# A change to a kernel

A Trainium2 kernel in raw Bass. Each change is traced through the code before it is run; then its result is given, and at the end why.

## The inputs

From the reference program:

~~~python
D_MODEL = 1024
BATCH = 1
SEQ = 1024
DEPTH = 1
A_HEADS = 4
A_QK_DIM = 64
A_WIDTH = A_HEADS * 2 * A_QK_DIM
Q_BLOCK = 128
N_BUCKETS = 32
MAX_DISTANCE = 128
B_HEADS = 4
B_HEAD_DIM = 64
B_WIDTH = B_HEADS * B_HEAD_DIM
B_DECAY_LORA = 64
B_AAA_LORA = 64
B_GATE_LORA = 128
B_LNX_EPS = 64e-5
C_GROUPS = 4
C_GROUP_DIM = 64
C_WIDTH = C_GROUPS * C_GROUP_DIM
CHUNK = 128
A_COLS = 3 * A_WIDTH
B_COLS = 3 * B_WIDTH + B_DECAY_LORA + B_AAA_LORA + B_GATE_LORA
C_COLS = 2 * C_WIDTH
IN_COLS = A_COLS + B_COLS + C_COLS
MIX_WIDTH = A_WIDTH + B_WIDTH + C_WIDTH
N_EXPERTS = 64
TOP_K = 8
N_GROUPS = 8
TOPK_GROUPS = 4
EXPERTS_PER_GROUP = N_EXPERTS // N_GROUPS
D_EXPERT = 256
D_SHARED = 256
ROUTED_SCALE = 2.5
EXPERT_BLOCK = 256
RMS_EPS = 1e-6
kernel_name = 'hybrid_diffattn_rwkv7_gmlp_moe_block'
~~~

The reference program's inputs, by name, type and shape:

~~~text
x: float32 [1, 1024, 1024]
c: float32 [1, 1024]
w_ada: float32 [1, 1024, 6144]
b_ada: float32 [1, 6144]
norm_pre_mix: float32 [1, 1024]
norm_post_mix: float32 [1, 1024]
norm_pre_ffn: float32 [1, 1024]
norm_post_ffn: float32 [1, 1024]
w_in: float32 [1, 1024, 3072]
w_out: float32 [1, 1024, 1024]
rel_bias_table: float32 [32, 4]
diff_lambda: float32 [1, 4, 64]
diff_subln: float32 [1, 128]
rwkv_mu: float32 [1, 1024]
rwkv_w0: float32 [1, 256]
rwkv_w2: float32 [1, 64, 256]
rwkv_a0: float32 [1, 256]
rwkv_a2: float32 [1, 64, 256]
rwkv_g2: float32 [1, 128, 256]
rwkv_k_k: float32 [1, 256]
rwkv_k_a: float32 [1, 256]
rwkv_r_k: float32 [1, 4, 64]
rwkv_lnx_g: float32 [1, 256]
rwkv_lnx_b: float32 [1, 256]
gmlp_ln_g: float32 [1, 256]
gmlp_ln_b: float32 [1, 256]
gmlp_w_s: float32 [1, 4, 128, 128]
gmlp_b_s: float32 [1, 4, 128]
router_w: float32 [1, 1024, 64]
router_bias: float32 [1, 64]
exp_w1: float32 [1, 64, 1024, 256]
exp_w3: float32 [1, 64, 1024, 256]
exp_w2: float32 [1, 64, 256, 1024]
shared_w1: float32 [1, 1024, 256]
shared_w3: float32 [1, 1024, 256]
shared_w2: float32 [1, 256, 1024]
~~~

## The kernel

This version passes the check below. Parts that the changes do not touch are left out, as marked.

~~~python
import concourse.bass as bass
from concourse import mybir
from contextlib import ExitStack
import math
import numpy as np
F32 = mybir.dt.float32
F32R = mybir.dt.float32r
ALU = mybir.AluOpType
ACT = mybir.ActivationFunctionType
AX = mybir.AxisListType
P = 128
D = 1024
S = 1024
NT = S // P
KC = D // P
BANK = 512
AH, AQK = 4, 64
# ... lines 18 to 22 left out
A_COLS, B_COLS = 3 * AW, 3 * BW + 64 + 64 + 128
# ... lines 24 to 31 left out
class Steps:
    def __init__(self, eng, sem):
        self.eng, self.sem, self.n = eng, sem, 0
# ... lines 35 to 38 left out
    def restart(self):
        self.eng.sem_inc(self.sem, 1)
        self.eng.sem_clear(self.sem)
        self.n = 0
def project(nc, io, dr, keep):
# ... lines 44 to 47 left out
    HALF = 2 * D
    GELU_AT = lambda t: 5 + 4 * t
    ADA_AT = [u for u in range(5, 6 * UNITS) if u % 5 in (0, 2, 4)][:2 * KC]
    with ExitStack() as ctx:
        sb = lambda n, s, dt=F32: ctx.enter_context(nc.sbuf_tensor(n, s, dt))
        spent = keep["spent"]
        def sem(n):
            spent.append(ctx.enter_context(nc.semaphore(n)))
            return spent[-1]
        hT = [sb(f"hT_{n}", [P, KC, S], F32R) for n in ("high", "low")]
        hT_at = (nc.sbuf_base + 31) // 32 * 32 - 2 * KC * S * 4
        w_at = hT_at + 2 * KC * S * 4
        w_raw = [sb(f"w_raw{j}", [P, KC, BANK]) for j in range(2)]
        w_high = [sb(f"w_in_high{j}", [P, KC, BANK], F32R) for j in range(2)]
        w_low = [nc.alloc_sbuf_tensor_at(f"w_in_low{j}", [P, KC, BANK], F32R, offset=w_at + j * KC * BANK * 4) for j in range(2)]
        acc = [sb(f"ada_sum{j}", [P, HALF]) for j in range(2)]
# ... lines 64 to 77 left out
        ada_first = [nc.alloc_sbuf_tensor_at(f"w_ada{n}", [P, HALF], F32, offset=hT_at + n * HALF * 4) for n in range(KC)]
# ... lines 79 to 83 left out
        table_b = nc.alloc_sbuf_tensor_at("table_b", [N_BUCKETS + 1, AH, P], F32, offset=BIAS_AT)
        oh = nc.alloc_sbuf_tensor_at("onehot", [N_BUCKETS + 1, 3 * P], F32, offset=flat_at)
        table = nc.alloc_sbuf_tensor_at("table", [N_BUCKETS + 1, AH], F32, offset=flat_at + 3 * P * 4)
        full = [acc[0][:, n * BANK:(n + 1) * BANK] for n in (2, 3, 0, 1)]
        h_bank = lambda b, k: bank[6 + k % 2] if b and k >= 4 else bank[4 + k % 4]
        bias_rows = acc[0][:, 0:AH * 3 * P].rearrange("p (h n) -> p h n", h=AH)
# ... lines 90 to 100 left out
        x_rstd, xn_ready, x_mm, hT_high, hT_low = sem("x_rstd"), [sem(f"xn_ready{b}") for b in range(2)], sem("x_mm"), sem("hT_high_done"), sem("hT_low_done")
# ... lines 102 to 116 left out
        def _(sp):
# ... lines 118 to 146 left out
            sp.wait_ge(x_mm, 2 * KC)
# ... lines 148 to 166 left out
            for h in range(AH):
                src = bass.AP(by_dist.tensor, h * P * 3 * P + P - 1, [[3 * P - 1, P], [1, 2 * P]])
# ... lines 169 to 175 left out
        def _(pool):
# ... lines 177 to 189 left out
            pool.wait_ge(x_mm, KC)
# ... lines 191 to 200 left out
        def _(act):
# ... lines 202 to 205 left out
            def split(g, i):
                act.wait_ge(w_in[g % 2][i], g // 2 * 16 + 16)
                act.copy(w_high[g % 2][:, pieces[i], :], w_raw[g % 2][:, pieces[i], :]).then_inc(high_done, 1)
            def x_squares(t):
                act.wait_ge(x_in[t], 16)
                step.then(act.activation(acc[1][:, 0:D], x[t], ACT.Square, accum_out=xs[:, 0, t:t + 1]))
# ... lines 212 to 223 left out
            for b in range(2):
                for k in range(KC):
                    if b == 0:
                        act.wait_ge(mod_ready, 1 + k // 4)
                    act.wait_ge(x_mm, b * KC + k + 1)
# ... lines 229 to 282 left out
        def _(dve):
# ... lines 284 to 297 left out
            def ada_add(part, k, src):
                a = acc[part % 2][:]
# ... lines 300 to 305 left out
            def ada_first_add(n, cs, k):
                a, src = acc[0][:, cs], ada_first[k][:, cs]
# ... lines 308 to 314 left out
            def low(g, i):
                dve.wait_ge(high_done, g * 4 + i + 1)
                tt(w_low[g % 2][:, pieces[i], :], w_raw[g % 2][:, pieces[i], :], w_high[g % 2][:, pieces[i], :], ALU.subtract).then_inc(low_done, 1)
# ... lines 318 to 434 left out
        def _(pe):
# ... lines 436 to 439 left out
            def first_column_sums(part, ps):
                for n in range((part.stop - part.start) // P):
                    at = part.start + n * P
                    q = mm(ps[:, n:n + 1], acc[0][:, at:at + P], one[:], start=True, stop=True)
                q.then_inc(ada_mm, 1)
            def column_sums(part, ps, at):
                pe.wait_ge(ada_sum, part * KC)
                for n in range(2 * KC):
                    q = mm(ps[:, at + n:at + n + 1], acc[part % 2][:, n * P:(n + 1) * P], one[:], start=True, stop=True)
                q.then_inc(ada_mm, 1)
            def transpose_x(b, k):
# ... lines 451 to 455 left out
                q.then_inc(x_mm, 1)
# ... lines 457 to 464 left out
            def unit_step(u, k):
                g, n = u // UNITS, u % UNITS
                w = (w_high[g % 2], w_low[g % 2])
# ... lines 468 to 507 left out
                t, at = divmod(u + 1 - GELU_AT(0), 4)
                if 1 <= t <= NT and at == 0:
                    if t == 1:
                        pe.wait_ge(wsT_done, 1)
                    pe.wait_ge(v_ready, t)
                    if t > 1:
                        pe.wait_ge(yc_ready, t - 1)
                    for c in range(CG):
                        q = mm(ps_s[:, c * CD:(c + 1) * CD], w_sT[:, c, :], z[:, t - 1, CW + c * CD:CW + (c + 1) * CD], start=True, stop=True)
                    q.then_inc(sv_mm, 1)
                if u == 3 * UNITS - 1:
                    column_sums(1, ps_m, 0)
                if u == 5 * UNITS - 1:
                    column_sums(2, ps_m, 2 * KC)
                if u == 5 * UNITS + 3:
                    pe.wait_ge(mod_ready, 3)
                    pe.transpose(ps_m[0:4 * KC, P:2 * P], mod[:], ident[:]).then_inc(mod_T, 1)
                if 5 * UNITS <= u < 5 * UNITS + AH:
                    h = u - 5 * UNITS
                    if h == 0:
                        pe.wait_ge(table_done, 2)
                        pe.wait_ge(yc_ready, NT)
                    else:
                        pe.wait_ge(bias_rows_ready, h)
                    mm(ps_s[:, 0:3 * P], table_b[:, h, :], oh[:], start=True, stop=True).then_inc(bias_mm, 1)
def load_exp_and_ln(nc, act):
    act.add_instruction(mybir.InstLoadActFuncSet(act_func_set_id=EXP_AND_LN, name=nc.get_next_instruction_name(),
                                                 engine=mybir.EngineType.Activation))
def attend(nc, io, dr, keep):
    with ExitStack() as ctx:
        sb = lambda n, s: ctx.enter_context(nc.sbuf_tensor(n, s, F32))
        cleared, keep["spent"] = keep["spent"], []
        spent = keep["spent"]
        def sem(n):
            spent.append(ctx.enter_context(nc.semaphore(n)))
            return spent[-1]
        ident, qT, kT, v, bias = keep["ident"], keep["qT"], keep["kT"], keep["v"], keep["bias"]
        lp, lam = sb("lambda_par", [P, 4, AQK]), sb("lambda", [P, 4])
        gain = sb("subln", [P, 2 * AQK])
        p = [[sb(f"p{b}{m}", [P, (S, S // 2)[b]]) for m in range(2)] for b in range(2)]
        attn = [sb(f"attn{b}", [P, (S, S // 2)[b]]) for b in range(2)]
        aT = [sb(f"attnT{b}", [P, (NT, NT // 2)[b], P]) for b in range(2)]
# ... lines 550 to 555 stand in the diff
        ps_t, ps_o = (ctx.enter_context(nc.psum_tensor(n, [P, BANK], F32)) for n in ("ps_attnT", "ps_o"))
        consts_in, lam_dot, lam_exp, dve_step, act_step = (sem(n) for n in (
            "att_consts_in", "lam_dot", "lam_exp", "att_dve_step", "att_act_step"))
# ... lines 559 to 564 stand in the diff
        N = len(ITEMS)
        halves = lambda n: [(a, min(a + 4, n + 1)) for a in range(0, n + 1, 4)]
        halves_to = lambda i: sum(len(halves(n)) for _, n in ITEMS[:i])
        block = ctx.enter_context(nc.Block())
        @block.gpsimd
        def _(pool):
            for s in cleared:
                pool.sem_clear(s)
        @block.sync
        def _(sp):
            sp.dma_start(lp[:], io["diff_lambda"].rearrange("l a b -> l (a b)").partition_broadcast(P)).then_inc(consts_in, 16)
            sp.dma_start(gain[:], io["diff_subln"][0:1, :].partition_broadcast(P)).then_inc(consts_in, 16)
# ... lines 577 to 588 stand in the diff
            step = Steps(act, act_step)
            def exponentials(i):
                L = (ITEMS[i][1] + 1) * P
                act.wait_ge(s_max, i + 1)
                if i >= 2:
                    act.wait_ge(a_ready, i - 1)
                for m in range(2):
                    q = act.activation(p[i % 2][m][:, 0:L], ps_s[i % 2][:, m, 0:L], ACT.Exp, bias=st[i % 4][:, m:m + 1],
                                       accum_out=st[i % 4][:, 2 + m:3 + m])
                q.then_inc(s_exp, 1)
            def copy_half(i, x):
                a, z = halves(ITEMS[i][1])[x]
                act.wait_ge(t_mm, halves_to(i) + x + 1)
                if i >= 2:
                    act.wait_ge(o_mm, i - 1)
                act.copy(aT[i % 2][:, a:z, :], ps_t[:, 0:(z - a) * P].rearrange("p (a n) -> p a n", n=P)).then_inc(t_read, 1)
            def stats(i):
                s = st[i % 4]
                act.wait_ge(o_mm, i + 1)
                act.activation(s[:, 5:6], s[:, 2:3], ACT.Square, scale=math.sqrt(RMS_EPS))
                step.then(act.activation(junk[:], ps_o[:, 0:P], ACT.Square, accum_out=s[:, 8:9]))
                step.then(act.activation(s[:, 9:10], s[:, 8:9], ACT.Ln, scale=1.0 / P, bias=s[:, 5:6]))
                act.activation(s[:, 10:11], s[:, 9:10], ACT.Exp, scale=-0.5).then_inc(o_rstd, 1)
            for r in range(N + 3):
                if 2 <= r < N + 2:
                    copy_half(r - 2, 0)
                if r >= 3:
                    stats(r - 3)
                if 2 <= r < N + 2 and ITEMS[r - 2][1] >= 4:
                    copy_half(r - 2, 1)
                if r < N:
                    exponentials(r)
                if r == 0:
                    act.wait_ge(lam_dot, 1)
                    act.activation(lam[:, 2:4], lam[:, 0:2], ACT.Exp).then_inc(lam_exp, 1)
        @block.vector
# ... lines 625 to 630 stand in the diff
                h, n = ITEMS[i]
                L = (n + 1) * P
                w = min(L, 2 * P)
                dve.wait_ge(s_mm, i + 1)
                if i >= 4:
                    dve.wait_ge(o_ready, i - 3)
                near = ps_s[i % 2][:, :, L - w:L]
                step.then(tt(near, near, bias[:, h, 2 * P - w:2 * P].unsqueeze(1).to_broadcast([P, 2, w]), ALU.add))
                dve.tensor_reduce(st[i % 4][:, 0:2], ps_s[i % 2][:, :, 0:L], AX.X, ALU.max, negate=True).then_inc(s_max, 1)
            def lambdas():
                dve.wait_ge(consts_in, 32)
                step.then(tt(lp[:, 0, :], lp[:, 0, :], lp[:, 1, :], ALU.mult))
                step.then(tt(lp[:, 2, :], lp[:, 2, :], lp[:, 3, :], ALU.mult))
                step.then(dve.tensor_reduce(lam[:, 0:1], lp[:, 0, :], AX.X, ALU.add))
                dve.tensor_reduce(lam[:, 1:2], lp[:, 2, :], AX.X, ALU.add).then_inc(lam_dot, 1)
                step.then(ts(gain[:], gain[:], 1.0 - LAMBDA_INIT, None, ALU.mult))
                dve.wait_ge(lam_exp, 1)
                step.then(tt(lam[:, 0:1], lam[:, 3:4], lam[:, 2:3], ALU.subtract))
                step.then(ts(lam[:, 0:1], lam[:, 0:1], -LAMBDA_INIT, None, ALU.add))
            def combine(i):
                L, s, a = (ITEMS[i][1] + 1) * P, st[i % 4], attn[i % 2]
                dve.wait_ge(s_exp, i + 1)
                if i >= 2:
                    dve.wait_ge(t_mm, halves_to(i - 1))
                step.then(dve.reciprocal(s[:, 4:5], s[:, 3:4]))
                step.then(stt(s[:, 4:5], s[:, 2:3], lam[:, 0:1], s[:, 4:5], ALU.mult, ALU.mult))
                stt(a[:, 0:L], p[i % 2][1][:, 0:L], s[:, 4:5], p[i % 2][0][:, 0:L], ALU.mult, ALU.add).then_inc(a_ready, 1)
            def normed(i):
                dve.wait_ge(o_rstd, i + 1)
                if i >= 2:
                    dve.wait_ge(o_out[i % 2], 16 * (i // 2))
                stt(o[i % 2][:], ps_o[:, 0:P], st[i % 4][:, 10:11], gain[:], ALU.mult, ALU.mult).then_inc(o_ready, 1)
            for r in range(N + 3):
                if r < N:
                    row_max(r)
                if r == 0:
                    lambdas()
                if r >= 3:
                    normed(r - 3)
                if 1 <= r <= N:
                    combine(r - 1)
        @block.tensor
# ... lines 673 to 712 left out
class Chunk:
    def __init__(self, sb, j):
# ... lines 715 to 725 left out
        self.ys, self.yq, self.yo = f("y", BW), f("y_sq", BW), f("y_out", BW)
# ... lines 727 to 737 left out
def rwkv(nc, io, dr, keep):
    HALF = math.exp(-0.5)
    with ExitStack() as ctx:
        sb = lambda n, s: ctx.enter_context(nc.sbuf_tensor(n, s, F32))
        cleared, keep["spent"] = keep["spent"], []
        spent = keep["spent"]
        def sem(n):
            spent.append(ctx.enter_context(nc.semaphore(n)))
            return spent[-1]
# ... lines 747 to 763 left out
        y_out = [sem(f"y_out{j}") for j in range(2)]
# ... lines 765 to 772 left out
        ta_mm, taT_ready, U_mm, U_ready, state_mm, state_ready, Y_mm, y_copy, y_var, y_rstd, y_ready = (sem(n) for n in (
            "ta_mm", "taT_ready", "U_mm", "U_ready", "state_mm", "state_ready", "Y_mm", "y_copy", "y_var", "y_rstd", "y_ready"))
# ... lines 775 to 791 left out
        at_mm = lambda c, k, e: (c * 7 + k) * 2 + e + 1
# ... lines 793 to 799 left out
        def _(sp):
            sp.wait_ge(keep["rwkv_in"], 16 * 14)
            sp.sem_inc(ready, 1)
            def store(c):
                sp.wait_ge(y_ready, c + 1)
                sp.dma_start(dr["ymix"][c * P:(c + 1) * P, AW:AW + BW], chunk[c % 2].yo[:]).then_inc(y_out[c % 2], 16)
# ... lines 806 to 808 left out
            for t in range(2):
                sp.wait_ge(y_out[t], 16)
# ... lines 811 to 814 left out
            for j in range(2):
                sp.wait_ge(y_out[j], 16 * NT // 2)
        @block.gpsimd
        def _(pool):
# ... lines 819 to 832 left out
            def bonus_value(c):
                w = chunk[c % 2]
                pool.wait_ge(bonus, c + 1)
                if c >= 2:
                    pool.wait_ge(y_ready, c - 1)
# ... lines 838 to 849 left out
        def _(act):
# ... lines 851 to 856 left out
            def copy_pow(c, k, e):
                dst = (pow2, pow4, pow8, None, pow2, pow4)[k]
                act.wait_ge(inv_mm, at_mm(c, k, e))
# ... lines 860 to 887 left out
            def copy_y(c):
                act.wait_ge(Y_mm, c + 1)
                if c >= 2:
                    act.wait_ge(y_ready, c - 1)
# ... lines 892 to 921 left out
            def copy_gate(c):
                act.wait_ge(lora_mm, c + 1)
                if c >= 6:
                    act.wait_ge(y_ready, c - 5)
# ... lines 926 to 989 left out
        def _(dve):
# ... lines 991 to 998 left out
            dve.sem_inc(state_ready, 1)
            dve.wait_ge(ready, 1)
            def add(c, k, e):
                w = chunk[c % 2]
                dst, src = (w.inv[:, heads(e), :], sums(e)) if k < 4 else (rhs_half(w, e), rhs_sums(e))
                dve.wait_ge(inv_mm, at_mm(c, k, e))
# ... lines 1005 to 1100 left out
            def y_final(c):
# ... lines 1102 to 1106 left out
                if c >= 2:
                    dve.wait_ge(y_out[c % 2], c // 2 * 16)
                tt(w.yo[:], w.ys[:], w.vb[:], ALU.add).then_inc(y_ready, 1)
# ... lines 1110 to 1385 left out
BLOCKS = E + (S * TOP_K - E) // P
# ... lines 1387 to 1391 left out
SLOTS_AT = 20640
XG_AT = [118944, 118944 + 4352, 165536, 165536 + 4352]
LISTS = S // P
# ... lines 1395 to 1412 left out
def norm_route_experts(nc, io, dr, keep, out):
    with ExitStack() as ctx:
        ends = {}
        def sb(n, s, dt=F32):
            made = ctx.enter_context(nc.sbuf_tensor(n, s, dt))
            ends[n] = nc.sbuf_base
            return made
        sem = lambda n: ctx.enter_context(nc.semaphore(n))
# ... lines 1421 to 1428 left out
        slot1_at = keep["parts_at"] + KC * D * 4
        post, scale, shift = (nc.alloc_sbuf_tensor_at(n, [P, D], F32, offset=slot1_at + j * D * 4) for j, n in enumerate(("post_scale", "scale2", "shift2")))
        e_bias = sb("router_bias", [P, E])
        ones, strict, before = sb("ones", [P, P]), sb("strict", [P, P]), sb("group_before", [P, NG, NG])
# ... lines 1433 to 1440 left out
        part = lambda n, s, offset: nc.alloc_sbuf_tensor_at(n, s, F32R, offset=offset)
        row_at = lambda n: ends[n] - D * 4
        w_out_s = [part("w_out_high", [P, KC, D], keep["parts_at"]), part("w_out_low", [P, KC, D], W_OUT_AT)]
# ... lines 1444 to 1448 left out
        cnt, more, nblk, end, ind, nbc = sb("counts", [E, 1]), sb("more", [E, 8]), sb("n_blocks", [E, 1]), sb("end", [E, 1]), sb("ended", [E, NB]), sb("nbc", [E, P])
# ... lines 1450 to 1452 left out
        consts_in, weights_in, zero_done, zero_out, dve_step, act_step = (sem(n) for n in (
            "r_consts_in", "r_weights_in", "r_zero_done", "r_zero_out", "r_dve_step", "r_act_step"))
        x_in, x2_out, h2_out = ([sem(f"{n}{j}") for j in range(2)] for n in ("r_x_in", "x2_out", "h2_out"))
        ym_in, acc_out, idx, idx_ready = keep["ym_in"], keep["acc_out"], keep["idx"], keep["idx_ready"]
        yT_high, yT_low, wo_high, wo_low, ws_high, ws_low, h2T_cast, h2T_low = (sem(n) for n in (
            "r_yT_high", "r_yT_low", "r_wo_high", "r_wo_low", "r_ws_high", "r_ws_low", "r_h2T_high", "r_h2T_low"))
        half_mm, yT_mm, proj_mm, up_mm, hT_mm, pos_mm, route_mm, aT_mm, down_mm = (sem(n) for n in (
# ... lines 1460 to 1481 left out
        def _(sp):
# ... lines 1483 to 1499 left out
            sp.wait_ge(zero_done, 1)
            sp.dma_start(dr["h2"][S:S + P, 0:D], lane[0].ysh[:]).then_inc(zero_out, 16)
            sp.dma_start(dr["h2"][S:S + P, D:], lane[0].ysh[:, 0:E]).then_inc(zero_out, 16)
            sp.dma_start(dr["acc"][S:S + P, :], lane[0].ysh[:]).then_inc(zero_out, 16)
            sp.dma_start(dr["lists"], io["c_lists"]).then_inc(lists_in, 16)
            for r in range(-1, NT + 2):
# ... lines 1506 to 1527 left out
                if r >= 2:
                    t = r - 2
                    sp.wait_ge(ysh_done, 2 * t + 2)
                    sp.dma_start(dr["acc"][rows(t), :], lane[t % 2].ysh[:]).then_inc(acc_out[t % 2], 16)
            for landed in (*x2_out, *h2_out):
                sp.wait_ge(landed, nth(NT))
            sp.wait_ge(zero_out, 48)
# ... lines 1535 to 1538 left out
        def _(pool):
# ... lines 1540 to 1544 left out
            for t in range(NT):
                w = lane[t % 2]
                pool.wait_ge(pos_done, t + 1)
                for n in range(TOP_K):
                    pool.indirect_dma_start(flat, bass.IndirectOffsetOnAxis(ap=w.dest[:, n:n + 1], axis=0), ids[:, t:t + 1], None).then_inc(lists_out[t % 2], 16)
# ... lines 1550 to 1554 left out
            pool.indirect_dma_start(list_rows[:], None, dr["lists"], bass.IndirectOffsetOnAxis(ap=row[:], axis=0)).then_inc(rows_in, 16)
# ... lines 1556 to 1561 left out
            for n in range(4):
                pool.wait_ge(idx_ready, n + 1)
                pool.indirect_dma_start(keep["xg"][n][:], None, dr["h2"], bass.IndirectOffsetOnAxis(ap=idx[n][:, 1:2], axis=0),
                                         bounds_check=S - 1, oob_is_err=False).then_inc(xg_in[n], 16)
            stage["gpsimd"](pool)
        @block.scalar
        def _(act):
# ... lines 1569 to 1593 left out
            def h_copy(t):
                w = lane[t % 2]
                act.wait_ge(hT_mm, t + 1)
                if t >= 2:
                    act.wait_ge(up_mm, t - 1)
# ... lines 1599 to 1613 left out
            def shared_out(t):
                w = lane[t % 2]
                if t == 0:
                    act.wait_ge(zero_out, 48)
# ... lines 1618 to 1622 left out
            def split_first():
                act.wait_ge(w13_in[0], 64)
                for which, k in PIECES:
                    act.copy(stage["w13_s"][0][0][:, which, k], stage["w13"][:, 0, which, k]).then_inc(stage["w_high"], 1)
# ... lines 1627 to 1672 left out
        def _(dve):
            step = Steps(dve, dve_step)
            tt, ts, stt = dve.tensor_tensor, dve.tensor_scalar, dve.scalar_tensor_tensor
            dve.memset(lane[0].ysh[:], 0.0).then_inc(zero_done, 1)
# ... lines 1677 to 1713 left out
            def shared_arg(t):
                w = lane[t % 2]
                dve.wait_ge(up_mm, t + 1)
# ... lines 1717 to 1802 left out
            def first_rows():
                dve.wait_ge(rows_T, 1)
                step.then(dve.tensor_copy(lists[:, 0:P], ps_c[:, 0:P]))
                for j in range(1, 4):
                    dve.tensor_copy(idx[j][:, 1:2], lists[:, j:j + 1]).then_inc(idx_ready, 1)
            def first_row():
                dve.wait_ge(first_in, 16)
                dve.tensor_copy(idx[0][:, 1:2], first[:]).then_inc(idx_ready, 1)
            def split_first(pieces):
                for n in pieces:
                    which, k = PIECES[n]
                    dve.wait_ge(stage["w_high"], n + 1)
                    tt(stage["w13_s"][0][1][:, which, k], stage["w13"][:, 0, which, k], stage["w13_s"][0][0][:, which, k],
                       ALU.subtract).then_inc(stage["w_low"], 1)
# ... lines 1817 to 1893 left out
        def _(pe):
# ... lines 1895 to 1938 left out
            def up(t, steps):
# ... lines 1940 to 1952 left out
                if steps[-1] == KC - 1:
                    q.then_inc(up_mm, 1)
# ... lines 1955 to 2034 left out
            mm(ps_b[:, 2 * E + 1:2 * E + 2], ind[:, 0:P], nblk[:], start=True, stop=True)
            mm(ps_a[:, NB:2 * NB], slot_step[:], ind[:], start=True, stop=True).then_inc(sched_mm, 1)
            transpose_act(NT - 2)
            down(NT - 2)
            transpose_act(NT - 1)
            down(NT - 1)
            pe.wait_ge(rows_in, 16)
            pe.transpose(ps_c[:, 0:P], list_rows[:], ident[:]).then_inc(rows_T, 1)
            stage["tensor"](pe)
def experts(nc, io, dr, keep, out, ctx):
    DE = D + E
    sem = lambda n: ctx.enter_context(nc.semaphore(n))
    ident, tab, lists, tab_done, x2_out = keep["ident"], keep["tab"], keep["list_ids"], keep["tab_done"], keep["x2_out"]
    raw = keep["w_experts"]
    w13 = raw[:, :, 0:2 * KC * F].rearrange("p s (a k f) -> p s a k f", a=2, k=KC)
    w2 = raw[:, :, 2 * KC * F:].rearrange("p s (k d) -> p s k d", k=FC)
    def at(n, s, offset, dt=F32):
        return nc.alloc_sbuf_tensor_at(n, s, dt, offset=offset)
    idx, xg, acc_out = keep["idx"], keep["xg"], keep["acc_out"]
    row = DE * 4
    xg01, xg23 = XG_AT[0], XG_AT[2]
    w2_s = [keep["w2_high"], at("w2_low", [P, FC, D], xg01 + 2 * row, F32R)]
    sg = at("act", [P, F], xg01 + 2 * row + 4 * BANK * 4)
    y1_at = xg01 + 2 * row + 4 * BANK * 4 + F * 4
    half1 = y1_at + 2 * D * 4
    small = xg23 + 2 * row + 5 * D * 4
    w13_at = W_OUT_AT - P * 4
    xT = [at("xT_high", [P, KC, P], y1_at + D * 4, F32R), at("xT_low", [P, KC, P], small - D * 4, F32R)]
    w13_s = [[at(f"w13_{n}0", [P, 2, KC, F], w13_at + j * 4 * D * 4, F32R) for j, n in enumerate(("high", "low"))],
             [at("w13_high1", [P, 2, KC, F], half1, F32R), at("w13_low1", [P, 2, KC, F], xg23 + 2 * row, F32R)]]
    y = [at("y_rows0", [P, D], half1 + 4 * D * 4), at("y_rows1", [P, D], y1_at)]
    assert half1 + 5 * D * 4 <= xg23
    aT_s = [at("actT_high", [P, FC, P], w13_at + 8 * D * 4, F32R), keep["actT_low"]]
    wslot = [at(f"slot_w{j}", [P, 1], small + j * 32) for j in range(4)]
    assert small + 4 * 32 <= w13_at and w13_at + 8 * D * 4 + FC * P * 4 < 224 * 1024
    banks = keep["rbank"]
    k8 = lambda x: x.rearrange("p b (k n) -> p (b k) n", k=KC // 2)
    ps_x, ps_y, ps_h = banks[:, 0:2, :], banks[:, 2:4, :], banks[:, 4, :]
    ps_a = banks[:, 5, 0:FC * P].rearrange("p (k n) -> p k n", k=FC)
    list_turns = lists[:, 0:NB // 4 * 4].rearrange("p (n c) -> p c n", c=4)
    held = sem("held")
    w13_in, w2_in = keep["w13_in"], keep["w2_in"]
    w13_ready, w2_ready = sem("w13_ready"), sem("w2_ready")
# ... lines 2078 to 2093 stand in the diff
        return eng.value_load(tab[0:1, ENDS + E - 1:ENDS + E], min_val=E, max_val=BLOCKS)
    def expert_of(eng, n):
        return eng.value_load(tab[0:1, bass.ds(n, 1)], min_val=0, max_val=E - 1)
    def slot_of(eng, n):
        return eng.value_load(tab[0:1, bass.ds(n + NB, 1)], min_val=0, max_val=SLOTS - 1)
    def sync(sp):
        def load(e, s, turn, after):
            if after is not None:
                sp.wait_ge(w_low, sp.value_load(tab[0:1, bass.ds(after + ENDS4, 1)], min_val=4, max_val=4 * BLOCKS))
            if after is not None or s >= PREFETCHED:
                load_up(sp, io, keep, e, s)
            if after is not None or s:
                before = (s - 1) % SLOTS
                sp.wait_ge(w2_in[before], turn * 32 + (32 if s else 0))
                sp.sem_inc(w2_ready, 1)
            if after is not None:
                sp.wait_ge(d_low, sp.value_load(tab[0:1, bass.ds(after + ENDS, 1)], min_val=1, max_val=BLOCKS))
            if after is not None or s >= PREFETCHED:
                load_down(sp, io, keep, e, s)
            sp.wait_ge(w13_in[s], turn * 64 + 64)
            sp.sem_inc(w13_ready, 1)
        for s in range(SLOTS):
            load(s, s, 0, None)
        sp.wait_ge(tab_done, 1)
        with sp.Fori(1, E // SLOTS) as i:
            for s in range(SLOTS):
                load(i * SLOTS + s, s, i, i * SLOTS + s - SLOTS)
        sp.wait_ge(w2_in[SLOTS - 1], E // SLOTS * 32)
        sp.sem_inc(w2_ready, 1)
        for half in range(2):
            sp.wait_ge(w_low, sp.value_load(tab[0:1, ENDS4 + E - SLOTS + 1 + half:ENDS4 + E - SLOTS + 2 + half], min_val=4, max_val=4 * BLOCKS))
            for t in range(4 * half, 4 * half + 4):
# ... lines 2126 to 2134 stand in the diff
        sp.wait_ge(outs, 16 * NT)
# ... lines 2136 to 2142 stand in the diff
            pool.indirect_dma_start(xg[j][:], None, dr["h2"], bass.IndirectOffsetOnAxis(ap=idx[j][:, 1:2], axis=0),
                                     bounds_check=S - 1, oob_is_err=False).then_inc(xg_in[j], 16)
        for j in range(2):
            pool.wait_ge(acc_out[j], 8 * NT)
        with pool.Fori(0, TURNS) as i:
            with pool.If(nb > i * 4):
                for j in range(4):
                    b = i * 4 + j
# ... lines 2151 to 2163 stand in the diff
        def x_copy(n, j):
            act.wait_ge(x_mm, n + 1)
            act.copy(xT[0][:], k8(ps_x)).then_inc(x_copied, 1)
            act.copy(wslot[j][:], xg[j][:, bass.ds(expert_of(act, n) + D, 1)]).then_inc(xw_ready, 1)
        def split(n, par, which):
            e, w = expert_of(act, n), slot_of(act, n)
            act.wait_ge(w13_ready, e + 1)
            for a in which:
                act.copy(w13_s[par][0][:, a], w13[:, bass.ds(w, 1), a].squeeze(1)).then_inc(w_high, 2)
        def down_operands(n):
            act.wait_ge(at_mm, n + 1)
            act.copy(aT_s[0][:], ps_a).then_inc(aT_high, 1)
            e, w = expert_of(act, n), slot_of(act, n)
            act.wait_ge(w2_ready, e + 1)
            act.wait_ge(dn_mm, n + 1)
            act.copy(w2_s[0][:], w2[:, bass.ds(w, 1)].squeeze(1)).then_inc(d_high, 1)
        def silu(n):
            act.wait_ge(up_mm, n + 1)
            act.activation(sg[:], ps_h[:, 0:F], ACT.Silu).then_inc(silu_done, 1)
        def y_copy(n, j):
            act.wait_ge(y_free, n + 3)
            act.wait_ge(dn_mm, n + 2)
            act.copy(y[j % 2][:].rearrange("p (b n) -> p b n", b=2), ps_y).then_inc(y_ready, 1)
        x_copy(0, 0)
        act.wait_ge(x2_out[1], 8 * NT)
        split(1, 1, range(2))
        act.wait_ge(acc_out[0], 8 * NT)
        silu(0)
        x_copy(1, 1)
        split(2, 0, range(1))
        act.wait_ge(acc_out[1], 8 * NT)
        with act.Fori(0, TURNS) as i:
            with act.If(nb > i * 4):
                for j in range(4):
                    b = i * 4 + j
                    down_operands(b)
                    y_copy(b - 1, (j + 3) % 4)
                    split(b + 2, j % 2, range(1, 2))
                    act.wait_ge(act_ready, b + 1)
                    silu(b + 1)
                    x_copy(b + 2, (j + 2) % 4)
                    split(b + 3, (j + 1) % 2, range(1))
        y_copy((nb + 3) // 4 * 4 - 1, 3)
        load_exp_and_ln(nc, act)
# ... lines 2208 to 2214 stand in the diff
    def vector(dve):
        dve.wait_ge(tab_done, 1)
        nb = n_blocks(dve)
        def indices(i, j):
            dve.wait_ge(y_free, i * 4 + j + 1)
            dve.tensor_copy(idx[j][:], list_turns[:, j, bass.ds(i, 2)]).then_inc(idx_ready, 1)
        def split_rest(n, par, which):
            w = slot_of(dve, n)
            for a in which:
                dve.wait_ge(w_high, n * 4 + 2 * a + 2)
                dve.tensor_tensor(w13_s[par][1][:, a], w13[:, bass.ds(w, 1), a].squeeze(1), w13_s[par][0][:, a],
                                  ALU.subtract).then_inc(w_low, 2)
        def act_rest(n):
            dve.wait_ge(aT_high, n + 1)
            dve.tensor_tensor(aT_s[1][:], ps_a, aT_s[0][:], ALU.subtract).then_inc(aT_ready, 1)
        def down_rest(n):
            w = slot_of(dve, n)
            dve.wait_ge(d_high, n + 1)
            dve.tensor_tensor(w2_s[1][:], w2[:, bass.ds(w, 1)].squeeze(1), w2_s[0][:], ALU.subtract).then_inc(d_low, 1)
        def x_rest(n):
            dve.wait_ge(x_copied, n + 1)
            dve.tensor_tensor(xT[1][:], k8(ps_x), xT[0][:], ALU.subtract).then_inc(x_low, 1)
        def activate(n, j):
            dve.wait_ge(silu_done, n + 1)
            dve.wait_ge(xw_ready, n + 1)
            dve.scalar_tensor_tensor(sg[:], sg[:], wslot[j][:], ps_h[:, F:2 * F], ALU.mult, ALU.mult).then_inc(act_ready, 1)
        x_rest(0)
        split_rest(1, 1, range(2))
        activate(0, 0)
        x_rest(1)
        with dve.Fori(0, TURNS) as i:
            with dve.If(nb > i * 4):
                for j in range(4):
                    b = i * 4 + j
                    split_rest(b + 2, j % 2, range(1))
                    act_rest(b)
                    indices(i, j)
                    down_rest(b)
                    split_rest(b + 2, j % 2, range(1, 2))
                    activate(b + 1, (j + 1) % 4)
                    x_rest(b + 2)
        dve.wait_ge(y_ready, (nb + 3) // 4 * 4 + 1)
# ... lines 2257 to 2262 stand in the diff
            if t + 1 < NT:
                times_post(t + 1)
            dve.wait_ge(keep["x2_in"][t // 4], 64)
            dve.wait_ge(posted, t + 1)
            dve.wait_ge(f_rstd, t + 1)
            dve.scalar_tensor_tensor(x2[t], acc_post[t][:], f_st[:, t, 2:3], x2[t], ALU.mult, ALU.add).then_inc(sums, 1)
    def tensor(pe):
        pe.wait_ge(tab_done, 1)
        nb = n_blocks(pe)
        pe.sem_inc(dn_mm, 1)
        def x_transpose(n, j, turn):
            pe.wait_ge(xg_in[j], turn * 16 + 16)
            for k in range(KC):
                q = pe.transpose(ps_x[:, k // 4, (k % 4) * P:(k % 4 + 1) * P], xg[j][:, 0:D].rearrange("p (c k) -> p k c", k=KC)[:, k, :], ident[:])
            q.then_inc(x_mm, 1)
        def up(n, par):
            pe.wait_ge(x_copied, n + 1)
            pe.wait_ge(w_high, n * 4 + 4)
            up_pass(n, par, 0, 0)
            pe.wait_ge(w_low, n * 4 + 4)
            up_pass(n, par, 0, 1)
            pe.wait_ge(x_low, n + 1)
            up_pass(n, par, 1, 0).then_inc(up_mm, 1)
        def up_pass(n, par, a, z):
            for k in range(KC):
                q = pe.matmul(ps_h.rearrange("p (a n) -> p a n", a=2), xT[a][:, k, :], w13_s[par][z][:, :, k, :],
                              start=(k + a + z == 0), stop=(k == KC - 1 and a == 1))
            return q
        def down(n):
            pe.wait_ge(y_ready, n + 1)
            pe.wait_ge(d_high, n + 1)
            down_pass(0, 0)
            pe.wait_ge(aT_ready, n + 1)
            down_pass(1, 0)
            pe.wait_ge(d_low, n + 1)
            down_pass(0, 1).then_inc(dn_mm, 1)
        def down_pass(a, z):
            for half in range(2):
                for k in range(FC):
                    q = pe.matmul(ps_y[:, half, :], aT_s[a][:, k, :], w2_s[z][:, k, half * BANK:(half + 1) * BANK],
                                  start=(k + a + z == 0), stop=(k == FC - 1 and z == 1))
            return q
# ... lines 2305 to 2308 left out
        with pe.Fori(0, TURNS) as i:
            with pe.If(nb > i * 4):
                for j in range(4):
                    b = i * 4 + j
                    pe.wait_ge(act_ready, b + 1)
                    for k in range(FC):
                        q = pe.transpose(ps_a[:, k, :], sg[:].rearrange("p (c k) -> p k c", k=FC)[:, k, :], ident[:])
                    q.then_inc(at_mm, 1)
# ... lines 2317 to 2319 left out
    return {"sync": sync, "gpsimd": gpsimd, "scalar": scalar, "vector": vector, "tensor": tensor,
            "w13_s": w13_s, "w13": w13, "w_high": w_high, "w_low": w_low}
def load_up(eng, io, keep, e, s):
    w13 = keep["w_experts"][:, s, 0:2 * KC * F].rearrange("p (a k f) -> p a k f", a=2, k=KC)
    for which, name in enumerate(("exp_w1", "exp_w3")):
        view = io[name][0].rearrange("e (p k) f -> e p k f", p=P)[bass.ds(e, 1)].squeeze(0)
# ... lines 2326 to 2328 left out
def load_down(eng, io, keep, e, s):
    w2 = keep["w_experts"][:, s, 2 * KC * F:].rearrange("p (k d) -> p k d", k=FC)
    view = io["exp_w2"][0].rearrange("e (p k) d -> e p k d", p=P)[bass.ds(e, 1)].squeeze(0)
# ... lines 2332 to 2338 left out
def constants():
# ... lines 2340 to 2349 left out
    return {
# ... lines 2351 to 2359 left out
        "c_thresholds": f(np.broadcast_to([-1] + [P * n for n in range(1, S // P)], (E, 8))),
# ... lines 2361 to 2365 left out
        "c_empty": f(S + np.arange(P)[:, None]),
        "c_lists": f(np.broadcast_to(S + np.arange(P)[None, :], (E * LISTS + 1, P))),
        "c_list_at": f(np.arange(E)[None, :] * S + 1),
        "c_halves": f(-math.exp(-0.5) * np.concatenate([s < SUB, s >= SUB], 1)),
    }
def build(nc, io, out, dr):
    with ExitStack() as ctx:
        sb = lambda n, s: ctx.enter_context(nc.sbuf_tensor(n, s, F32))
        w2_high = ctx.enter_context(nc.sbuf_tensor("w2_high", [P, FC, D], F32R))
        keep = {"spent": [], "w2_high": w2_high, "ident": sb("ident", [P, P])}
# ... lines 2376 to 2378 left out
        with ExitStack() as qkv:
            for n, s in (("qT", [P, AH, S]), ("kT", [P, AH, S]), ("v", [P, NT, AW])):
                keep[n] = qkv.enter_context(nc.sbuf_tensor(n, s, F32))
            keep["bias"] = nc.alloc_sbuf_tensor_at("bias", [P, AH, 2 * P], F32, offset=BIAS_AT)
# ... lines 2383 to 2385 left out
            for n, s in (("wa0", [P, 2 * BW]), ("k_k", [P, BW]), ("k_a", [P, BW]), ("r_k", [P, BW]), ("lnx_g", [P, BW]),
                         ("lnx_b", [P, BW]), ("wa2", [P, 2 * BW]), ("g2", [P, BW]), ("mask4", [P, 4, SUB]), ("masks", [P, 4, SUB]), ("cum_m", [P, P]),
                         ("halves_m", [P, 2])):
                keep["rwkv"][n] = nc.alloc_sbuf_tensor_at(n, s, F32, offset=at)
                at += 4 * math.prod(s[1:])
            keep["mixed"] = [nc.alloc_sbuf_tensor_at(f"p_mixed{j}", [P, B_COLS], F32, offset=MIXED_AT + j * B_COLS * 4) for j in range(NT)]
# ... lines 2392 to 2396 left out
        keep["actT_low"] = nc.alloc_sbuf_tensor_at("actT_low", [P, FC, second_half], F32R, offset=keep["upper_at"])[:, :, 0:P]
        keep["tab"] = ctx.enter_context(nc.sbuf_tensor("tab", [1, 2 * NB + 2 * E], mybir.dt.int32))
        keep["ym_in"] = [ctx.enter_context(nc.semaphore(f"ymix_in{j}")) for j in range(2)]
        keep["ymix_first"] = [nc.alloc_sbuf_tensor_at(f"ymix_first{j}", [P, D], F32, offset=YMIX_AT + j * D * 4) for j in range(2)]
        keep["idx_ready"] = ctx.enter_context(nc.semaphore("idx_ready"))
        keep["idx"] = [ctx.enter_context(nc.sbuf_tensor(f"idx{j}", [P, 2], mybir.dt.int32)) for j in range(4)]
        keep["xg_in"], keep["acc_out"] = ([ctx.enter_context(nc.semaphore(f"{n}{j}")) for j in range(m)] for n, m in (("xg_in", 4), ("acc_out", 2)))
        keep["xg"] = [nc.alloc_sbuf_tensor_at(f"gathered{j}", [P, D + E], F32, offset=XG_AT[j]) for j in range(4)]
        for n in ("w13_in", "w2_in"):
            keep[n] = [ctx.enter_context(nc.semaphore(f"{n}{s}")) for s in range(SLOTS)]
        keep["w_out"] = nc.alloc_sbuf_tensor_at("w_out", [P, KC, D], F32, offset=W_OUT_AT)
        rwkv(nc, io, dr, keep)
        keep["post_in"], keep["x2_in"] = ctx.enter_context(nc.semaphore("post_in")), [ctx.enter_context(nc.semaphore(f"x2_kept_in{n}")) for n in range(2)]
        slots_at = (nc.sbuf_base + 31) // 32 * 32
        assert slots_at <= SLOTS_AT
        free_at, slots_at = slots_at, SLOTS_AT
        keep["w_experts"] = nc.alloc_sbuf_tensor_at("w_experts", [P, SLOTS, 3 * KC * F], F32, offset=slots_at)
        keep["parts_at"] = slots_at
        assert slots_at + SLOTS * 3 * KC * F * 4 <= XG_AT[0]
        keep["post2"] = nc.alloc_sbuf_tensor_at("post2", [P, D], F32, offset=slots_at + (3 * KC + 2 * KC) * F * 4)
        keep["x2"] = [nc.alloc_sbuf_tensor_at(f"x2_kept{half}", [P, 4, D], F32, offset=slots_at + (1 + half) * 3 * KC * F * 4) for half in range(2)]
        keep["acc_at"] = [slots_at + n * D * 4 for n in (0, 1, 2, 3, 4, 5, 11, 16, 17)]
        with nc.sbuf_tensor("w_prefetched", [P, (SLOTS_AT - free_at) // 4 + PREFETCHED * 3 * KC * F], F32):
            norm_route_experts(nc, io, dr, keep, out)
DUMP = ["rows", "mixed", "ymix", "x2", "h2", "acc", "out_x"]
_INS = ['x', 'c', 'w_ada', 'b_ada', 'norm_pre_mix', 'norm_post_mix', 'norm_pre_ffn', 'norm_post_ffn',
        'w_in', 'w_out', 'rel_bias_table', 'diff_lambda', 'diff_subln', 'rwkv_mu', 'rwkv_w0', 'rwkv_w2', 'rwkv_a0', 'rwkv_a2',
        'rwkv_g2', 'rwkv_k_k', 'rwkv_k_a', 'rwkv_r_k', 'rwkv_lnx_g', 'rwkv_lnx_b', 'gmlp_ln_g', 'gmlp_ln_b', 'gmlp_w_s', 'gmlp_b_s',
        'router_w', 'router_bias', 'exp_w1', 'exp_w3', 'exp_w2', 'shared_w1', 'shared_w3', 'shared_w2']
def kernel(**inputs):
    import concourse.bacc as bacc
    from concourse.bass_utils import run_bass_kernel_spmd
    nc = bacc.Bacc("TRN2", target_bir_lowering=False, num_devices=1, dynamic_dma_scratch_size=8192)
    arrays, io = {}, {}
    for name, a in [(n, np.ascontiguousarray(inputs[n])) for n in _INS] + list(constants().items()):
        arrays[f"in_{name}"] = a
        io[name] = nc.dram_tensor(f"in_{name}", a.shape, mybir.dt.from_np(a.dtype), kind="ExternalInput").ap()
    out = nc.dram_tensor("out_x", (1, S, D), F32, kind="ExternalOutput").ap()
    dr = {
        "rows": nc.dram_tensor("rows", (1, 6 * D), F32).ap(),
        "mixed": nc.dram_tensor("mixed", (S, B_COLS), F32).ap(),
        "bias_by_dist": nc.dram_tensor("bias_by_dist", (AH, P, 3 * P), F32).ap(),
        "x2": nc.dram_tensor("x2", (S, D), F32).ap(),
# ... lines 2440 to 2445 stand in the diff
    r = run_bass_kernel_spmd(nc, [arrays], core_ids=[0])
    return r.results[0]["out_x"]
~~~

## The check

Each version is built for the chip and then run in the instruction-level simulator with its race detector on. The run must end, and the outputs must be finite and agree with the reference within bounds. A version can fail by a data race, a semaphore race, a deadlock, NaN or inf, wrong values, a read of memory that it has not written, or a refusal by the build. The simulator fills memory that was never written with NaN and refuses most reads of bytes that still belong to an earlier tile.

## Change 1, to the kernel above

~~~diff
--- before.py
+++ after.py
@@ -550,6 +550,7 @@
         o = [sb(f"o{b}", [P, P]) for b in range(2)]
         junk = sb("squares", [P, P])
         st = [sb(f"soft_stats{b}", [P, 12]) for b in range(4)]
+        zero = sb("zero_rows", [P, D])
         ps_long = ctx.enter_context(nc.psum_tensor("ps_long", [P, 2, S], F32))
         ps_short = ctx.enter_context(nc.psum_tensor("ps_short", [P, 2, S // 2], F32))
         ps_s = (ps_long, ps_short)
@@ -559,6 +560,7 @@
         s_mm, s_max, s_exp, a_ready, t_mm, t_read, o_mm, o_rstd, o_ready = (sem(n) for n in (
             "scores_mm", "scores_max", "scores_exp", "attn_ready", "attnT_mm", "attnT_copied", "o_mm", "o_rstd", "o_ready"))
         o_out, mixed_in = [sem(f"o_out{b}") for b in range(2)], sem("mixed_in")
+        zero_done, zero_out = sem("att_zero_done"), sem("att_zero_out")
         mixed = keep["mixed"]
         assert nc.sbuf_base <= MIXED_AT
         ITEMS = [(h, n) for h in range(AH) for a in range(NT // 2) for n in (NT - 1 - a, a)]
@@ -577,12 +579,16 @@
             rwkv_constants(nc, io, dr, keep, sp)
             for c in range(NT):
                 sp.dma_start(mixed[c][:], dr["mixed"][c * P:(c + 1) * P, :]).then_inc(mixed_in, 16)
+            sp.wait_ge(zero_done, 1)
+            for t in range(NT):
+                sp.dma_start(dr["acc1"][t * P:(t + 1) * P, :], zero[:]).then_inc(zero_out, 16)
             for i, (h, n) in enumerate(ITEMS):
                 sp.wait_ge(o_ready, i + 1)
                 sp.dma_start(dr["ymix"][n * P:(n + 1) * P, h * P:(h + 1) * P], o[i % 2][:]).then_inc(o_out[i % 2], 16)
             for b in range(2):
                 sp.wait_ge(o_out[b], 16 * (N // 2))
             sp.wait_ge(mixed_in, 16 * NT)
+            sp.wait_ge(zero_out, 16 * NT)
         @block.scalar
         def _(act):
             load_exp_and_ln(nc, act)
@@ -625,6 +631,7 @@
         def _(dve):
             step = Steps(dve, dve_step)
             tt, ts, stt = dve.tensor_tensor, dve.tensor_scalar, dve.scalar_tensor_tensor
+            dve.memset(zero[:], 0.0).then_inc(zero_done, 1)
             dve.memset(keep["rwkv"]["wa2"][64:128, BW:], 0.0)
             dve.memset(keep["rwkv"]["wa2"][0:64, 0:BW], 0.0)
             def row_max(i):
@@ -2078,16 +2085,21 @@
     w_high, w_low, x_low = sem("w_high"), sem("w_low"), sem("x_low")
     aT_high, d_high, d_low = sem("aT_high"), sem("d_high"), sem("d_low")
     xg_in, idx_ready = keep["xg_in"], keep["idx_ready"]
-    x_mm, x_copied, xw_ready, up_mm, silu_done, act_ready, at_mm, aT_ready, dn_mm, y_ready, y_out, y_free = (
+    x_mm, x_copied, xw_ready, up_mm, silu_done, act_ready, at_mm, aT_ready, dn_mm, y_ready, y_free = (
         sem(n) for n in ("x_mm", "x_copied", "xw_ready", "up_mm", "silu_done", "act_ready",
-                         "at_mm", "aT_ready", "dn_mm", "y_ready", "e_y_out", "e_y_free"))
+                         "at_mm", "aT_ready", "dn_mm", "y_ready", "e_y_free"))
+    y_out, sums_of = [sem(f"e_y_out{j}") for j in range(2)], [dr["acc"], dr["acc1"]]
     TURNS = (BLOCKS + 3) // 4
+    slots_at = keep["parts_at"]
     post, x2 = keep["post2"], [keep["x2"][t // 4][:, t % 4, :] for t in range(NT)]
     acc_tile = [nc.alloc_sbuf_tensor_at(f"acc_tile{t}", [P, D], F32, offset=keep["acc_at"][t]) for t in range(NT)]
     acc_post = [nc.alloc_sbuf_tensor_at(f"acc_post{t}", [P, D], F32, offset=W_OUT_AT + t * D * 4) for t in range(NT)]
     squares = [nc.alloc_sbuf_tensor_at(f"acc_squares{n}", [P, D], F32, offset=half1 + n * D * 4) for n in range(2)]
+    acc1_at = [slots_at + n * D * 4 for n in (18, 19, 20, 21, 22, 23)] + [half1 + n * D * 4 for n in (2, 3)]
+    acc1_tile = [nc.alloc_sbuf_tensor_at(f"acc1_tile{t}", [P, D], F32, offset=acc1_at[t]) for t in range(NT)]
     f_st = nc.alloc_sbuf_tensor_at("f_stats", [P, NT, 3], F32, offset=keep["acc_at"][NT])
-    f_step, acc_in = sem("f_act_step"), [sem(f"acc_in{t}") for t in range(NT)]
+    f_step, acc_in, acc1_in = sem("f_act_step"), [sem(f"acc_in{t}") for t in range(NT)], [sem(f"acc1_in{t}") for t in range(NT)]
+    f_added = sem("f_added")
     f_rstd, posted, sums, outs = sem("f_rstd"), sem("f_posted"), sem("f_sums"), sem("f_out")
     ENDS, ENDS4 = 2 * NB, 2 * NB + E
     def n_blocks(eng):
@@ -2126,9 +2138,15 @@
                 sp.dma_start(keep["x2"][half][:, t % 4, :], dr["x2"][t * P:(t + 1) * P, :]).then_inc(keep["x2_in"][half], 16)
         sp.wait_ge(d_low, sp.value_load(tab[0:1, ENDS + E - SLOTS + 1:ENDS + E - SLOTS + 2], min_val=1, max_val=BLOCKS))
         sp.dma_start(keep["post2"][:], dr["rows"][:, 5 * D:6 * D].partition_broadcast(P)).then_inc(keep["post_in"], 16)
-        sp.wait_ge(y_out, n_blocks(sp) * 16)
+        nb = n_blocks(sp)
+        sp.wait_ge(y_out[1], nb // 2 * 16)
         for t in range(NT):
-            sp.dma_start(acc_tile[t][:], dr["acc"][t * P:(t + 1) * P, :]).then_inc(acc_in[t], 16)
+            sp.dma_start(acc_tile[t][:], dr["acc1"][t * P:(t + 1) * P, :]).then_inc(acc_in[t], 16)
+        sp.wait_ge(y_out[0], (nb + 1) // 2 * 16)
+        sp.wait_ge(w_low, (nb + 3) // 4 * 16 + 8)
+        sp.wait_ge(dn_mm, (nb + 3) // 4 * 4 + 1)
+        for t in range(NT):
+            sp.dma_start(acc1_tile[t][:], dr["acc"][t * P:(t + 1) * P, :]).then_inc(acc1_in[t], 16)
         for t in range(NT):
             sp.wait_ge(sums, t + 1)
             sp.dma_start(out[0][t * P:(t + 1) * P, :], x2[t]).then_inc(outs, 16)
@@ -2136,7 +2154,7 @@
     def gpsimd(pool):
         pool.wait_ge(tab_done, 1)
         nb = n_blocks(pool)
-        pool.sem_inc(y_free, 3)
+        pool.sem_inc(y_free, 2)
         def gather(n, j):
             pool.wait_ge(idx_ready, n + 1)
             pool.sem_inc(held, 1)
@@ -2151,13 +2169,14 @@
                     pool.wait_ge(x_mm, b + 1)
                     pool.wait_ge(xw_ready, b + 1)
                     gather(b + 4, j)
+                    pool.wait_ge(y_out[j % 2], (i * 2 + j // 2) * 16)
+                    pool.sem_inc(y_free, 1)
                     pool.wait_ge(y_ready, b + 2)
                     pool.sem_inc(held, 1)
-                    pool.wait_ge(y_out, b * 16)
-                    pool.sem_inc(y_free, 1)
-                    pool.indirect_dma_start(dr["acc"], bass.IndirectOffsetOnAxis(ap=idx[j][:, 0:1], axis=0), y[j % 2][:], None,
-                                            bounds_check=S - 1, oob_is_err=False, compute_op=ALU.add).then_inc(y_out, 16)
-        pool.wait_ge(y_out, (nb + 3) // 4 * 64)
+                    pool.indirect_dma_start(sums_of[j % 2], bass.IndirectOffsetOnAxis(ap=idx[j][:, 0:1], axis=0), y[j % 2][:], None,
+                                            bounds_check=S - 1, oob_is_err=False, compute_op=ALU.add).then_inc(y_out[j % 2], 16)
+        for j in range(2):
+            pool.wait_ge(y_out[j], (nb + 3) // 4 * 32)
     def scalar(act):
         act.wait_ge(tab_done, 1)
         nb = n_blocks(act)
@@ -2208,7 +2227,7 @@
         f_after = Steps(act, f_step)
         act.wait_ge(w_low, (nb + 3) // 4 * 16 + 8)
         for t in range(NT):
-            act.wait_ge(acc_in[t], 16)
+            act.wait_ge(f_added, t + 1)
             f_after.then(act.activation(squares[t % 2][:], acc_tile[t][:], ACT.Square, accum_out=f_st[:, t, 0:1]))
             f_after.then(act.activation(f_st[:, t, 1:2], f_st[:, t, 0:1], ACT.Ln, scale=1.0 / D, bias=keep["eps"][:, 0:1]))
             act.activation(f_st[:, t, 2:3], f_st[:, t, 1:2], ACT.Exp, scale=-0.5).then_inc(f_rstd, 1)
@@ -2257,6 +2276,9 @@
         dve.wait_ge(keep["post_in"], 16)
         def times_post(t):
             dve.wait_ge(acc_in[t], 16)
+            dve.wait_ge(acc1_in[t], 16)
+            dve.tensor_tensor(acc_tile[t][:], acc_tile[t][:], acc1_tile[t][:], ALU.add).then_inc(f_added, 1)
+            dve.wait_ge(f_added, t + 1)
             dve.tensor_tensor(acc_post[t][:], acc_tile[t][:], post[:], ALU.mult).then_inc(posted, 1)
         times_post(0)
         for t in range(NT):
@@ -2440,6 +2462,7 @@
         "h2": nc.dram_tensor("h2", (S + P, D + E), F32).ap(),
         "lists": nc.dram_tensor("lists", (E * LISTS + 1, P), F32).ap(),
         "acc": nc.dram_tensor("acc", (S + P, D), F32).ap(),
+        "acc1": nc.dram_tensor("acc1", (S + P, D), F32).ap(),
         "ymix": nc.dram_tensor("ymix", (S, D), F32).ap(),
     }
     build(nc, io, out, dr)
~~~

### Trace

1. Hunks in order.
 - `attend` gets `zero_rows` [P, D] (4096 B a partition) and two semaphores. DVE memsets it, and SP stores it to `acc1` eight times, then waits 128.
 - In `experts`, `y_out` becomes two semaphores and `sums_of` alternates `acc` and `acc1`.
 - `acc1_tile` gets eight addresses: slot units 18 to 23 and `half1` units 2 and 3.
 - `acc1_in` and `f_added` are new.
 - SP loads `acc1` into `acc_tile` after `y_out[1]`, then `acc` into `acc1_tile` after `y_out[0]`, `w_low` and `dn_mm`.
 - Pool starts `y_free` at 2 and moves its increment ahead of the `y_ready` wait.
 - ACT waits `f_added`; DVE adds the two tiles first.
 - DRAM `acc1` [S+P, D] is declared.

2. Zeroing. The memset raises `zero_done` to 1, and SP waits 1 before it stores rows 0..1023. `sp.wait_ge(zero_out, 16 * NT)` closes the stores inside the block. Rows 1024..1151 stay unwritten, but the scatter has `bounds_check=S - 1` and the loads stop at row 1023. SBUF growth is 4 KiB against `assert nc.sbuf_base <= MIXED_AT`; the value of `MIXED_AT` is left out, so no sum can be formed. An fp32 memset in SBUF is a legal VectorE operation.

3. Pool counts. Block b = 4i+j waits `y_out[j % 2] >= (i*2 + j//2)*16`.
 - b=0 and b=1 wait 0; b=2 and b=3 wait 16; b=4 waits 32, for blocks 0 and 2; b=7 waits 48, for 1, 3 and 5.
 - So scatter b-2 has landed before scatter b is issued to the same DRAM tensor. One accumulate is in flight per tensor and per semaphore. That meets the Trainium skill's DMA page, which says an accumulate must wait for the earlier access to the same bytes, and that two DMAs in flight should not share one semaphore.
 - The final wait, `(nb + 3) // 4 * 32`, equals two scatters per turn per parity.

4. Does the moved `y_free` release y too early or lock up?
 - After block b's increment `y_free` is b+3. ACT's `y_copy(b)` waits b+3, so it runs after scatter b-2, the last reader of `y[b % 2]`.
 - `y_copy(-1)` waits 2, the initial value.
 - Pool increments before it waits `y_ready` b+2, and `y_copy(b)` produces that value, so there is no cycle.
 - In the last block, N4-1 with N4 = (nb+3)//4*4, the copy after ACT's loop finds N4+2.

5. Does `indices` overwrite an index still in use? It waits `y_free >= b+1`, reached in pool block b-2 after scatter b-4 has landed, the last reader of column 0. Column 1 is read by gather b, and `x_rest(b)` ran in DVE iteration b-2, behind `x_copied`, `x_mm` and `xg_in`. The pool point needs `y_copy(b-3)` and indices(b-2), both behind DVE's position at b. No lock follows.

6. Tail, first loads. Slots are 24576 B, six 4096-byte units: w13 in the first four (a=0 in two, a=1 in two), w2 in the last two. `acc_tile` uses units 0..5, 11 and 16. After `y_out[1] >= nb//2*16` the last odd block below nb is done. If nb is odd, block nb-1 may still run, but every expert has a block (threshold -1), so nb-1 belongs to expert 63 in slot 3. Experts 60, 61 and 62 are finished with those units.

7. Tail, second loads. `acc1_tile[0..5]` are units 18..23, exactly slot 3; units 18 and 19 are w13 a=0. Who still reads slot 3?
 - w2 (22, 23): `down_operands(N4-1)` and `down_rest(N4-1)`, both before `down(N4-1)`, which brings `dn_mm` to N4+1. Ordered.
 - w13 by DVE: `split_rest(N4+1)` ends at `w_low` = 4*(N4+2) = (nb+3)//4*16+8. Ordered.
 - w13 by ACT: `split(b + 3, (j + 1) % 2, range(1))` at b = N4-1 is split(N4+2, 0, a=0). DVE never pairs it with a `w_low` increment, since its loop stops at b+2.

8. Does another wait cover that last ACT copy? ACT's order in iteration N4-1 is down_operands, y_copy(N4-2), split(N4+1, a=1), silu(N4), x_copy(N4+1), split(N4+2, a=0); `y_copy(N4-1)` follows the loop.
 - `w_low` at its final value needs split(N4+1), earlier than the copy.
 - `dn_mm` N4+1 needs d_high, aT_ready, d_low and `y_ready` N4, from y_copy(N4-2): all earlier.
 - The copy signals only `w_high`, at 4*N4+10; `up(N4)` needs 4*N4+4.
 - `y_out[0] >= (nb+1)//2*16` needs at most even block N4-2, hence y_copy(N4-2): earlier.
 - `y_out[1] >= nb//2*16` reaches block N4-1 only if nb = N4. Then scatter N4-1 needs y_copy(N4-1), after the copy, and all is ordered.

9. Numbers: nb=95 gives N4=96. SP waits `y_out[1]` 47*16 (block 93), `y_out[0]` 48*16 (block 94), `w_low` 392, `dn_mm` 97. ACT may still be in silu(96), x_copy(97) or split(98) while SP writes units 18 and 19. For nb=96, `y_out[1]` 48*16 covers block 95 and orders it. So three residues of nb modulo 4 expose the copy.

10. Which slot does `slot_of(N4+2)` give? The table construction is left out. An index past nb has to be an expert at most 63 by `max_val=E - 1`. The old tail wrote slot 0 and parts of slots 1 and 2 after nb scatters only, and left slot 3 alone. That agrees with padding blocks naming expert 63, slot 3. The value remains an inference.

11. `half1` units 2 and 3 belong to `w13_high1`. Its last writer is split(N4+1), its last DVE reader precedes the final `w_low`, and PE's up(N4-1) precedes down(N4-1) by the act chain. ACT's `squares` use units 0 and 1. Disjoint.

12. DVE tail. `acc_in` and `acc1_in` are waited; the in-place add increments `f_added`, and DVE waits on it before it reads the result. ACT waits the same t+1. The operands are fp32 SBUF tiles. acc plus acc1 holds all contributions, so the values are right. About a dozen added semaphores cannot be summed from the printed lines.

13. Weighing. The scatter protocol, zeroing and final sum hold. The exposed access is SP's load into units 18 and 19 against ACT's trailing prefetch copy, which no wait covers unless nb is a multiple of 4. The copied result is discarded, so the outputs would stay right and a race report would be the symptom. The forecast is a data race, tempered by the unseen nb and table.

Verdict before the run: it fails with a data race (chance of passing: 42 in 100).

### Result

The version failed with a data race.

~~~text
RaceCondition: Single-core race (core 0)
WRITE(acc1_tile0_8031) without proper synchronization with prior op READ(w_experts_7984) which is Activation instruction #1626, but this WRITE is only synchronized with Activation instructions through #1622. The current op is SDMA packets on HWDGE queue of SP (qSPDynamicHW) engines 0,1,2,3,4,5,6,7,8,9,10,11,12,13,14,15 (#630 on engine 0).
Prior Instruction I-9898 : ACT TensorCopy out=[dt.float32r@w13_high0_8002_set:[[4096, 128], [1, 2048]]] in=[dt.float32@w_experts_7984_set:R[Activation_tmp_9903][[24576, 128], [1, 2048]]]  update:S[w_high]+=2
Current Instruction I-8491 :  SP DMACopy wait:S[dn_mm]>=R[SP_tmp_8488] out=[dt.float32@acc1_tile0_8031_set:[[1024, 128], [1, 1024]]] in=[dt.float32@acc_set:[[1024, 128], [1, 1024]]] queue=qSPDynamicHW mode=Copy oob_is_err=True cce_op=AluOpType.bypass single_packet=False ant_dge_precooked=True  update:S[acc1_in0]+=16
~~~

## Trying a fix

Steps 7 to 9 found this. `acc1_tile0` is unit 18, and ACT #1626 is the trailing a=0 copy into `w13_high0`; SP's `dn_mm` wait covers ACT only through #1622. SP needs that copy's own signal, `w_high` at (nb+3)//4*16+10.

~~~diff
--- before.py
+++ after.py
@@ -2145,4 +2145,5 @@
         sp.wait_ge(y_out[0], (nb + 1) // 2 * 16)
         sp.wait_ge(w_low, (nb + 3) // 4 * 16 + 8)
+        sp.wait_ge(w_high, (nb + 3) // 4 * 16 + 10)
         sp.wait_ge(dn_mm, (nb + 3) // 4 * 4 + 1)
         for t in range(NT):
~~~

Before the loop `w_high` is 10: four from block 0, four from block 1, two from block 2. Each block adds 4, so the new target is the final value, raised by the trailing copy itself, and no increment is left to race. The copy waits on nothing that SP does later, so no cycle forms. The remaining risk is a fault that stopped behind this one, in the left-out loops or in the later tail. Chance of passing: 88 in 100.

The patched version passed the check.

The run bears out that the added wait closes the reported race and that no other fault shows in the simulator; the patched version was not run on a chip. One attribution is false: "SP's `dn_mm` wait covers ACT only through #1622". The later ACT point comes from the final `w_low`, behind split(N4+1). The four counts from block 0 rest on `PIECES`, which is left out; the printed waits for `n * 4 + 4` agree with them. The patch orders the reported read before the load, and gives up only the overlap of the second loads with ACT's last `silu`, `x_copy` and trailing copy.

## Why change 1 failed

Under the check, a DMA write into reused SBUF must be ordered after the earlier reader, even a reader whose result is dropped. The rule comes from the message and the code. A count that another engine raises from earlier data does not cover a later read.

Before the change the tail tiles never used slot 3, so SP's tail loads needed no wait on the last prefetch.

On a chip the copy could read overwritten bytes, but its result is dead. `up(N4+2)` would need `w_low` 4*N4+12, which never comes, and DVE's reuse of that area waits for `y_ready` N4+1. Only the checker objects; a chip was not run.

The trace in hindsight. The forecast before the first run was right. Steps 7 to 9 decided it, and they hold; step 8 also gives the `w_high` count that the repair waits for. Step 10 rested on the left-out table and inferred slot 3; the reported overlap of `acc1_tile0` with the read of `w_experts` confirms it. The failure also shows that nb in this run is not a multiple of 4. The doubts about `MIXED_AT` and the semaphore total are settled, since the build went through. The scatter protocol in steps 3 to 5 is supported by the patched version, which keeps it unchanged and passes.

To carry over. When a tail phase reuses a buffer that a software-pipelined loop prefetches from, find the last prefetch read, including one whose result nobody uses. Check that a wait reaches that read's own increment, or one that is ordered after it, for every remainder of the trip count.
